# Issue order of GPSIMD work in the activation preparation of the chunked input projection

A Trainium2 kernel in Tile, reviewed for correctness before it was run.

## The reference

~~~python
import jax, jax.numpy as jnp
from jax import lax
import numpy as np
D_MODEL = 4096
BATCH = 1
SEQ = 256
DEPTH = 1
GRID_W = 64
CTX_LEN = 256
EXPAND = 2
MIX_W = EXPAND * D_MODEL
LRU_W = MIX_W // 2
POOL_W = MIX_W - LRU_W
LRU_HEADS = 16
LRU_HEAD_DIM = LRU_W // LRU_HEADS
CONV_W = 4
CONV_LEFT = 1
LRU_C = 8.0
POOL_WINDOWS = (2, 4, 8, 16)
POOL_GROUPS = len(POOL_WINDOWS)
POOL_GROUP_DIM = POOL_W // POOL_GROUPS
EPS = 1e-6
kernel_name = 'hybrid_rglru_pool_dit_block'
def rmsnorm(x, g):
    xf = x.astype(jnp.float32)
    y = xf * lax.rsqrt(jnp.mean(xf * xf, axis=-1, keepdims=True) + EPS) * g.astype(jnp.float32)
    return y.astype(x.dtype)
def modulate(h, shift, scale):
    return h * (1.0 + scale) + shift
def depthwise_conv(u, w, b):
    L = u.shape[1]
    up = jnp.pad(u, ((0, 0), (CONV_LEFT, CONV_W - 1 - CONV_LEFT), (0, 0)))
    y = b
    for k in range(CONV_W):
        y = y + up[:, k:k + L] * w[k]
    return y
def rglru_coeffs(u, lam, w_r, b_r, w_i, b_i):
    uf = u.astype(jnp.float32)
    Bn, L, _ = uf.shape
    uh = uf.reshape(Bn, L, LRU_HEADS, LRU_HEAD_DIM)
    r = jax.nn.sigmoid(jnp.einsum('blhi,hij->blhj', uh, w_r.astype(jnp.float32)).reshape(Bn, L, LRU_W) + b_r.astype(jnp.float32))
    i = jax.nn.sigmoid(jnp.einsum('blhi,hij->blhj', uh, w_i.astype(jnp.float32)).reshape(Bn, L, LRU_W) + b_i.astype(jnp.float32))
    log_a = (-LRU_C * jax.nn.softplus(-lam.astype(jnp.float32))) * r
    a = jnp.exp(log_a)
    b = jnp.sqrt(-jnp.expm1(2.0 * log_a)) * (i * uf)
    return a, b
def linear_scan(a, b, h0, reverse, return_seq):
    aT = jnp.swapaxes(a, 0, 1)
    bT = jnp.swapaxes(b, 0, 1)
    def step(h, ab):
        at, bt = ab
        h = at * h + bt
        return h, (h if return_seq else None)
    h_last, hs = lax.scan(step, h0, (aT, bT), reverse=reverse)
    return (jnp.swapaxes(hs, 0, 1) if return_seq else None), h_last
def rglru_branch(xa_lat, xa_ctx, conv_w, conv_b, lam, w_r, b_r, w_i, b_i, ctx_out):
    u_lat = depthwise_conv(xa_lat, conv_w, conv_b)
    u_ctx = depthwise_conv(xa_ctx, conv_w, conv_b)
    ys_lat, ys_ctx = [], []
    for d, reverse in enumerate((False, True)):
        a_c, b_c = rglru_coeffs(u_ctx, lam[d], w_r[d], b_r[d], w_i[d], b_i[d])
        h0 = jnp.zeros((u_ctx.shape[0], LRU_W), jnp.float32)
        hs_c, h_c = linear_scan(a_c, b_c, h0, reverse, ctx_out)
        a_l, b_l = rglru_coeffs(u_lat, lam[d], w_r[d], b_r[d], w_i[d], b_i[d])
        hs_l, _ = linear_scan(a_l, b_l, h_c, reverse, True)
        ys_lat.append(hs_l)
        ys_ctx.append(hs_c)
    y_lat = ys_lat[0] + ys_lat[1]
    y_ctx = (ys_ctx[0] + ys_ctx[1]) if ctx_out else None
    return y_lat, y_ctx
def centred_mean(v, w):
    L = v.shape[-2]
    left = w // 2
    right = w - 1 - left
    S = jnp.concatenate([jnp.zeros_like(v[..., :1, :]), lax.cumsum(v, axis=v.ndim - 2)], axis=-2)
    t = np.arange(L)
    lo = np.maximum(t - left, 0)
    hi = np.minimum(t + right, L - 1) + 1
    sums = jnp.take(S, jnp.asarray(hi), axis=-2) - jnp.take(S, jnp.asarray(lo), axis=-2)
    cnt = jnp.asarray((hi - lo).astype(np.float32))[:, None]
    return sums / cnt
def pool_branch(u, w_pool, b_pool, scale):
    uf = u.astype(jnp.float32)
    grp = uf.reshape(uf.shape[:-1] + (POOL_GROUPS, POOL_GROUP_DIM))
    outs = [centred_mean(grp[..., g, :], w) - grp[..., g, :] for g, w in enumerate(POOL_WINDOWS)]
    z = jnp.stack(outs, axis=-2)
    y = jnp.einsum('...gi,gij->...gj', z, w_pool.astype(jnp.float32)).reshape(uf.shape) + b_pool
    return y * scale
def layer(x, ctx, c, c_ctx, w_ada, b_ada, g_norm, w_in, conv_w, conv_b, lam,
          w_r, b_r, w_i, b_i, w_pool, b_pool, pool_scale, w_out, last):
    D = D_MODEL
    Bn, L, _ = x.shape
    rows = L // GRID_W
    ctx_out = not last
    mod = jax.nn.silu(c) @ w_ada + b_ada
    shift, scale, gate = jnp.split(mod, 3, axis=-1)
    h = modulate(rmsnorm(x, g_norm), shift[:, None], scale[:, None])
    proj = h @ w_in
    xa, xb, ga, gb = jnp.split(proj, [LRU_W, MIX_W, MIX_W + LRU_W], axis=-1)
    if ctx_out:
        mod_c = jax.nn.silu(c_ctx) @ w_ada + b_ada
        shift_c, scale_c, gate_c = jnp.split(mod_c, 3, axis=-1)
        hc = modulate(rmsnorm(ctx, g_norm), shift_c, scale_c)
        proj_c = hc @ w_in
    else:
        mod_c = jax.nn.silu(c_ctx) @ w_ada[:, :2 * D] + b_ada[:2 * D]
        shift_c, scale_c = jnp.split(mod_c, 2, axis=-1)
        hc = modulate(rmsnorm(ctx, g_norm), shift_c, scale_c)
        proj_c = hc @ w_in[:, :LRU_W]
    xa_c = proj_c[..., :LRU_W]
    ya, ya_c = rglru_branch(xa, xa_c, conv_w, conv_b, lam, w_r, b_r, w_i, b_i, ctx_out)
    yb = pool_branch(xb.reshape(Bn, rows, GRID_W, POOL_W), w_pool, b_pool, pool_scale).reshape(Bn, L, POOL_W)
    mixed = jnp.concatenate([ya * jax.nn.silu(ga.astype(jnp.float32)),
                             yb * jax.nn.silu(gb.astype(jnp.float32))], axis=-1).astype(x.dtype)
    x_new = (x + gate[:, None] * (mixed @ w_out)).astype(x.dtype)
    if ctx_out:
        _, xb_c, ga_c, gb_c = jnp.split(proj_c, [LRU_W, MIX_W, MIX_W + LRU_W], axis=-1)
        yb_c = pool_branch(xb_c, w_pool, b_pool, pool_scale)
        mixed_c = jnp.concatenate([ya_c * jax.nn.silu(ga_c.astype(jnp.float32)),
                                   yb_c * jax.nn.silu(gb_c.astype(jnp.float32))], axis=-1).astype(ctx.dtype)
        ctx_new = (ctx + gate_c * (mixed_c @ w_out)).astype(ctx.dtype)
    else:
        ctx_new = None
    return x_new, ctx_new
def setup_inputs(seed: int = 0) -> dict:
    key = jax.random.key(seed)
    ks = jax.random.split(key, 20)
    D = D_MODEL
    f32 = jnp.float32
    x = jax.random.normal(ks[0], (BATCH, SEQ, D), f32)
    c = jax.random.normal(ks[1], (BATCH, D), f32)
    ctx = jax.random.normal(ks[2], (BATCH, CTX_LEN, D), f32)
    c_ctx = jax.random.normal(ks[3], (D,), f32)
    w_ada = jax.random.normal(ks[4], (DEPTH, D, 3 * D), f32) * (0.5 * D ** -0.5)
    b_ada = 0.01 * jax.random.normal(ks[5], (DEPTH, 3 * D), f32)
    g_norm = 1.0 + 0.05 * jax.random.normal(ks[6], (DEPTH, D), f32)
    w_in = jax.random.normal(ks[7], (DEPTH, D, 2 * MIX_W), f32) * D ** -0.5
    conv_w = jax.random.normal(ks[8], (DEPTH, CONV_W, LRU_W), f32) * CONV_W ** -0.5
    conv_b = 0.01 * jax.random.normal(ks[9], (DEPTH, LRU_W), f32)
    a_target = jax.random.uniform(ks[10], (DEPTH, 2, LRU_W), f32, minval=0.9, maxval=0.999) ** (1.0 / LRU_C)
    lru_lambda = jnp.log(a_target) - jnp.log1p(-a_target)
    w_rgate = jax.random.normal(ks[11], (DEPTH, 2, LRU_HEADS, LRU_HEAD_DIM, LRU_HEAD_DIM), f32) * LRU_HEAD_DIM ** -0.5
    b_rgate = 0.01 * jax.random.normal(ks[12], (DEPTH, 2, LRU_W), f32)
    w_igate = jax.random.normal(ks[13], (DEPTH, 2, LRU_HEADS, LRU_HEAD_DIM, LRU_HEAD_DIM), f32) * LRU_HEAD_DIM ** -0.5
    b_igate = 0.01 * jax.random.normal(ks[14], (DEPTH, 2, LRU_W), f32)
    w_pool = jax.random.normal(ks[15], (DEPTH, POOL_GROUPS, POOL_GROUP_DIM, POOL_GROUP_DIM), f32) * POOL_GROUP_DIM ** -0.5
    b_pool = 0.01 * jax.random.normal(ks[16], (DEPTH, POOL_W), f32)
    pool_scale = 1.0 + 0.1 * jax.random.normal(ks[17], (DEPTH, POOL_W), f32)
    w_out = jax.random.normal(ks[18], (DEPTH, MIX_W, D), f32) * MIX_W ** -0.5
    g_final = 1.0 + 0.05 * jax.random.normal(ks[19], (D,), f32)
    return {'x': x, 'c': c, 'ctx': ctx, 'c_ctx': c_ctx, 'w_ada': w_ada, 'b_ada': b_ada,
            'g_norm': g_norm, 'w_in': w_in, 'conv_w': conv_w, 'conv_b': conv_b,
            'lru_lambda': lru_lambda, 'w_rgate': w_rgate, 'b_rgate': b_rgate,
            'w_igate': w_igate, 'b_igate': b_igate, 'w_pool': w_pool, 'b_pool': b_pool,
            'pool_scale': pool_scale, 'w_out': w_out, 'g_final': g_final}
def reference(x, c, ctx, c_ctx, w_ada, b_ada, g_norm, w_in, conv_w, conv_b, lru_lambda,
              w_rgate, b_rgate, w_igate, b_igate, w_pool, b_pool, pool_scale, w_out, g_final):
    for l in range(DEPTH):
        x, ctx = layer(x, ctx, c, c_ctx, w_ada[l], b_ada[l], g_norm[l], w_in[l], conv_w[l], conv_b[l],
                       lru_lambda[l], w_rgate[l], b_rgate[l], w_igate[l], b_igate[l],
                       w_pool[l], b_pool[l], pool_scale[l], w_out[l], last=(l == DEPTH - 1))
    return rmsnorm(x, g_final)
_drawn_inputs = setup_inputs
def setup_inputs(seed=0):
    import zlib
    import numpy as np
    out = dict(_drawn_inputs(seed))
    spreads = {}
    factors = {'b_ada': 2.9,
     'g_norm': 2.701,
     'conv_b': 4.109,
     'b_rgate': 64.0,
     'b_igate': 64.0,
     'b_pool': 8.0,
     'pool_scale': 4.641}
    for name, (base, spread) in spreads.items():
        noise = np.random.default_rng([zlib.crc32(name.encode()), seed]).standard_normal(out[name].shape)
        drawn = base * np.exp(spread * noise) if base else spread * noise
        out[name] = __import__('jax').numpy.asarray(drawn.astype(out[name].dtype))
    for name, factor in factors.items():
        out[name] = (out[name] * factor).astype(out[name].dtype)
    return out
~~~

## The kernel before

This version passed the check below.

~~~python
from contextlib import ExitStack
import concourse.bass as bass
import concourse.tile as tile
from concourse import mybir
from concourse._compat import with_exitstack
F32 = mybir.dt.float32
F32R = mybir.dt.float32r
AF = mybir.ActivationFunctionType
ALU = mybir.AluOpType
ADD, SUB, MUL = ALU.add, ALU.subtract, ALU.mult
P = 128
D = 4096
KT = D // P
T = 256
T2 = 2 * T
HEADS = 16
KEEP = 8
DELAY = 8
GATE3 = (0.08, 0.7)
GATE_FROM, GATE_END = 0.9, 0.99
SPILL_Y = 10
FETCH_X = 12
EPS = 1e-6
POOL_ADDS = 3
EARLY = 4
NPREP = 3
LAGS = (0, 4, 6, 8, 10)
LRU_SPAN = 91
RAWB, HIB, LOB = 9, 4, 3
LOOK = 5
LOOK_A = 4
X_STEP = 2
SHARES = (16, 4, 0, 0, 0, 0, 0, 0, 0)
CHUNKS = (2, 4, 4, 4, 4, 4, 4, 4, 2)
AHEAD = 22
AHEAD_FROM = 48 - AHEAD
SPILLS = 6
W = 1024
_VEC = {}
_n = 0
for _name, _cnt in (("b_ada", 96), ("g_norm", 32), ("conv_w", 128), ("conv_b", 32),
                    ("lam", 64), ("b_r", 64), ("b_i", 64), ("b_pool", 32),
                    ("pool_scale", 32), ("g_final", 32)):
    _VEC[_name] = (_n, _cnt)
    _n += _cnt
NVEC = _n
def spread(main, side, lo=0.0, hi=1.0):
    out, done, n = [], 0, len(main)
    a, b = lo * n, hi * n
    for i, m in enumerate(main):
        out.append(m)
        want = min(len(side), max(0, int((i + 1 - a) / (b - a) * len(side) + 1e-9)))
        while done < want:
            out.append(side[done])
            done += 1
    return out + side[done:]
@with_exitstack
def block_kernel(ctx, tc, xc, cvec, vecs, consts, w_ss, w_gate, w_xa, w_lat0, w_lat2, w_lat, w_pool, w_rec, w_out, out):
    nc = tc.nc
    act, dve, pe = nc.scalar, nc.vector, nc.tensor
    cpool = ctx.enter_context(tc.tile_pool(name="consts", bufs=1))
    spool = ctx.enter_context(tc.tile_pool(name="slots", bufs=62))
    tpool = ctx.enter_context(tc.tile_pool(name="temps", bufs=14))
    dram = ctx.enter_context(tc.tile_pool(name="spill", bufs=1, space=bass.MemoryType.DRAM))
    rawp = ctx.enter_context(tc.tile_pool(name="raw", bufs=RAWB))
    hip = ctx.enter_context(tc.tile_pool(name="hi", bufs=HIB))
    lop = ctx.enter_context(tc.tile_pool(name="lo", bufs=LOB))
    ps_mm = ctx.enter_context(tc.tile_pool(name="ps_mm", bufs=4, space=bass.MemoryType.PSUM))
    ps_2 = ctx.enter_context(tc.tile_pool(name="ps_2", bufs=2, space=bass.MemoryType.PSUM))
    def slot(name, dt=F32):
        return spool.tile([P, 512], dt, name=name, tag="s")
    def temp(name, dt=F32):
        return tpool.tile([P, 512], dt, name=name, tag="t")
    def mm_tile():
        return ps_mm.tile([P, 512], F32, name="mm", tag="mm")
    def wide_tile():
        return ps_2.tile([P, 1024], F32, name="wide", tag="wide")
    def load_raw(src):
        t = rawp.tile([P, W], F32, name="raw", tag="raw")[:, :src.shape[-1]]
        nc.sync.dma_start(out=t, in_=src)
        return t
    def load_w(src, eng=None):
        raw = load_raw(src)
        width = src.shape[-1]
        hi = hip.tile([P, W], F32R, name="hi", tag="hi")[:, :width]
        act.copy(out=hi, in_=raw)
        lo = lop.tile([P, W], F32R, name="lo", tag="lo")[:, :width]
        (eng or dve).tensor_tensor(out=lo, in0=raw, in1=hi.bitcast(F32), op=SUB)
        return hi, lo
    def run(events):
        queues = {}
        for kind, look in (("w", LOOK), ("a", LOOK_A)):
            queues[kind] = [[e for e in events if e[0] == kind], [], 0, look]
        for e in events:
            if e[0] == "s":
                e[1]()
                continue
            for kind in ("w", "a"):
                q = queues[kind]
                q[2] += e[0] == kind
                while len(q[1]) < min(len(q[0]), q[2] + q[3]):
                    n = q[0][len(q[1])]
                    q[1].append(load_w(n[1], n[3]) if kind == "w" else load_raw(n[1]))
            q = queues[e[0]]
            r, q[1][q[2] - 1] = q[1][q[2] - 1], None
            e[2](r)
    def W_(src, f, eng=None):
        return ("w", src, f, eng)
    def A_(src, f):
        return ("a", src, f)
    def S_(f):
        return ("s", f)
    def split(hi, lo, src):
        act.copy(out=hi, in_=src)
        dve.tensor_tensor(out=lo, in0=src, in1=hi.bitcast(F32), op=SUB)
    cst = cpool.tile([P, 276], F32, name="cst")
    nc.sync.dma_start(out=cst, in_=consts)
    ident = cst[:, 0:4]
    sel = cst[:, 4:20].rearrange("p (v m) -> p v m", v=4)
    inv_cnt = cst[:, 20:276].rearrange("p (g t) -> p g t", g=4)
    sc = temp("sc")[:, 0:2 * KT].rearrange("p (k v) -> p k v", v=2)
    nc.sync.dma_start(out=sc, in_=cvec)
    vec = cpool.tile([P, NVEC], F32, name="vec")
    ones = cpool.tile([P, P], F32, name="ones")
    nc.gpsimd.memset(ones, 1.0)
    def vcol(name, i):
        o = _VEC[name][0] + i
        return vec[:, o:o + 1]
    def vrange(name, a, b):
        o = _VEC[name][0]
        return vec[:, o + a:o + b]
    sig = temp("sig")[:, 0:2 * KT].rearrange("p (k v) -> p k v", v=2)
    act.activation(out=sig, in_=sc, func=AF.Sigmoid)
    sc6 = cpool.tile([P, KT, 6], F32, name="sc6")
    nc.gpsimd.memset(sc6, 0.0)
    dve.tensor_tensor(out=sc6[:, :, 2:4], in0=sc, in1=sig, op=MUL)
    act.activation(out=sig, in_=sig, func=AF.Sqrt)
    def rstd_of(ps, r):
        w = temp("rw")[:, 0:ps.shape[-1]]
        dve.tensor_scalar(out=ps, in0=ps, scalar1=1.0 / D, scalar2=EPS, op0=MUL, op1=ADD)
        act.activation(out=w, in_=ps, func=AF.Sqrt)
        dve.reciprocal(out=w, in_=w)
        dve.tensor_tensor(out=ps, in0=ps, in1=w, op=MUL)
        dve.tensor_tensor(out=ps, in0=ps, in1=w, op=MUL)
        dve.scalar_tensor_tensor(out=r, in0=ps, scalar=-3.0, in1=w, op0=ADD, op1=MUL)
    colA = cpool.tile([P, KT, 2], F32, name="colA")
    colB = cpool.tile([P, KT, 2], F32, name="colB")
    gate = cpool.tile([P, KT], F32, name="gate")
    b1, gn, gf = vrange("b_ada", 32, 64), vrange("g_norm", 0, 32), vrange("g_final", 0, 32)
    NC = len(CHUNKS)
    chunk_kt, ss_base, xa_base = [], [0], [0]
    k0 = 0
    for n in CHUNKS:
        chunk_kt.append((k0, n))
        k0 += n
        ss_base.append(ss_base[-1] + n * 8)
        xa_base.append(xa_base[-1] + n * 4)
    def take_rows(rows_ps, nv, width):
        rb = temp("rows")
        act.copy(out=rb[0:nv, :width], in_=rows_ps[0:nv, :width])
        return rb
    def to_cols(rb, nv, width, dst):
        cols = mm_tile()
        nb = width // P
        for b in range(nb):
            pe.matmul(out=cols[:, nv * b:nv * b + nv], lhsT=rb[0:nv, b * P:(b + 1) * P], rhs=ident[0:nv, 0:nv],
                      start=True, stop=True)
        dst(cols[:, 0:nv * nb].rearrange("p (b v) -> p b v", v=nv))
    def finish_mod(c, shift, scale):
        k0, n = chunk_kt[c]
        def b3(ap):
            return ap.unsqueeze(2).broadcast_to([P, n, 2])
        A, B = colA[:, k0:k0 + n, :], colB[:, k0:k0 + n, :]
        dve.tensor_tensor(out=B, in0=shift, in1=b3(vrange("b_ada", k0, k0 + n)), op=ADD)
        dve.tensor_tensor(out=A, in0=scale, in1=b3(b1[:, k0:k0 + n]), op=ADD)
        dve.tensor_tensor(out=A, in0=A, in1=b3(gn[:, k0:k0 + n]), op=MUL)
    def accumulate(raw, j, width, k, accs, nv, part, fins, first, last):
        seg = raw[:, j * width:(j + 1) * width]
        for v in range(nv):
            s = sc6[:, k, 2 + v:3 + v]
            if first:
                dve.tensor_scalar(out=accs[v][:, :width], in0=seg, scalar1=s, scalar2=None, op0=MUL)
            elif not last:
                dve.scalar_tensor_tensor(out=accs[v][:, :width], in0=seg, scalar=s, in1=accs[v][:, :width],
                                         op0=MUL, op1=ADD)
            else:
                for h in range(width // part):
                    fin = temp("fin")
                    cut = slice(h * part, (h + 1) * part)
                    dve.scalar_tensor_tensor(out=fin[:, :part], in0=seg[:, cut], scalar=s, in1=accs[v][:, cut],
                                             op0=MUL, op1=ADD)
                    fins[h, v] = fin
    def ada_units(c):
        k0, n = chunk_kt[c]
        part = n * P
        width = 2 * part
        per = W // width
        nt = KT // per
        shared = [i for i in range(nt) if (i + 1) * SHARES[c] // nt > i * SHARES[c] // nt]
        own = [i for i in range(nt) if i not in shared]
        total = len(shared) * per * 2 + (4 if own else 0)
        st = {"n": 0}
        def product(lhsT, rhs):
            if st["n"] == 0:
                st["rows"] = mm_tile()
            pe.matmul(out=st["rows"][0:4, :part], lhsT=lhsT, rhs=rhs, start=(st["n"] == 0), stop=(st["n"] == total - 1))
            st["n"] += 1
        def unit(i):
            def f(raw):
                for j in range(per):
                    k = i * per + j
                    if i in shared:
                        for h in range(2):
                            o = j * width + h * part
                            product(sc6[:, k, 2 - 2 * h:6 - 2 * h], raw[:, o:o + part])
                        continue
                    first = i == own[0] and j == 0
                    if first:
                        st["accs"] = [wide_tile(), wide_tile()]
                        st["fin"] = {}
                    accumulate(raw, j, width, k, st["accs"], 2, part, st["fin"], first, i == own[-1] and j == per - 1)
            return A_(w_ss[ss_base[c] + i], f)
        def rows():
            for m in range(4 if own else 0):
                product(sel[:, m, :], st["fin"][m // 2, m % 2][:, :part])
            st["rb"] = take_rows(st["rows"], 4, part)
        def cols():
            to_cols(st["rb"], 4, part, lambda cols: finish_mod(c, cols[:, :, 0:2], cols[:, :, 2:4]))
        return [unit(i) for i in range(nt)], S_(rows), S_(cols)
    def gate_units(grp):
        st = {}
        def unit(k):
            def f(raw):
                if k == 0:
                    st["accs"] = [wide_tile()]
                    st["fin"] = {}
                accumulate(raw, 0, W, k, st["accs"], 1, 512, st["fin"], k == 0, k == KT - 1)
            return A_(w_gate[grp, k], f)
        def rows():
            r = mm_tile()
            for h in range(2):
                pe.matmul(out=r[0:2, :], lhsT=sel[:, h, 0:2], rhs=st["fin"][h, 0], start=(h == 0), stop=(h == 1))
            st["rb"] = take_rows(r, 2, 512)
        def cols():
            o = grp * 8
            def dst(cols):
                g = gate[:, o:o + 8].rearrange("p (h b) -> p b h", h=2)
                bias = vrange("b_ada", 64 + o, 64 + o + 8).rearrange("p (h b) -> p b h", h=2)
                dve.tensor_tensor(out=g, in0=cols, in1=bias, op=ADD)
            to_cols(st["rb"], 2, 512, dst)
        return [unit(k) for k in range(KT)], S_(rows), S_(cols)
    hT = [None] * KT
    hc = [None] * KT
    def prep_h(k):
        def f():
            x = xt[k]
            if k >= CHUNKS[0]:
                nc.gpsimd.tensor_tensor(out=x, in0=x, in1=rstd, op=MUL)
            h = mm_tile()
            for v in range(2):
                cut = slice(v * T, (v + 1) * T)
                act.activation(out=h[:, cut], in_=x[:, cut], func=AF.Identity, scale=colA[:, k, v:v + 1],
                               bias=colB[:, k, v:v + 1])
            hi, lo = temp("hhi", F32R), temp("hlo", F32R)
            split(hi, lo, h)
            hc[k] = (hi, lo)
            xt[k] = None
        return S_(f)
    def load_x(k):
        def f():
            xt[k] = slot("x")
            act.dma_start(out=xt[k], in_=xc[k])
        return S_(f)
    def keep_h(k):
        def f():
            hi, lo = hc[k]
            t = slot("hT", F32R)
            act.copy(out=t[:, 0:T], in_=hi.bitcast(F32)[:, 0:T])
            act.copy(out=t[:, T:T2], in_=lo.bitcast(F32)[:, 0:T])
            hT[k] = t
            hc[k] = None
        return S_(f)
    acc = [None] * 32
    xa_sp = [None] * (2 * KEEP) + [dram.tile([P, 512], F32, name=f"xa_sp{o}") for o in range(2 * KEEP, 32)]
    ya_sp = [dram.tile([P, 512], F32, name=f"ya_sp{h}") for h in range(HEADS)]
    def xa_units(c):
        k0, n = chunk_kt[c]
        per = W // n // P
        def unit(i):
            def f(w):
                hi, lo = (t.rearrange("p (k m) -> p k m", k=n) for t in w)
                for j in range(per):
                    o = i * per + j
                    ps = mm_tile()
                    for k in range(n):
                        a, b = hc[k0 + k]
                        wh, wl = hi[:, k, j * P:(j + 1) * P], lo[:, k, j * P:(j + 1) * P]
                        pe.matmul(out=ps, lhsT=wh, rhs=a, start=(k == 0), stop=False)
                        pe.matmul(out=ps, lhsT=wh, rhs=b, start=False, stop=False)
                        pe.matmul(out=ps, lhsT=wl, rhs=a, start=False, stop=(k == n - 1))
                    if c == 0:
                        acc[o] = slot("acc")
                        act.copy(out=acc[o], in_=ps)
                    elif c < NC - 1 and o % 4 < POOL_ADDS:
                        part = temp("part")
                        act.copy(out=part, in_=ps)
                        nc.gpsimd.tensor_tensor(out=acc[o], in0=acc[o], in1=part, op=ADD)
                    else:
                        dve.tensor_tensor(out=acc[o], in0=ps, in1=acc[o], op=ADD)
                    if c == NC - 1 and o >= 2 * KEEP:
                        nc.sync.dma_start(out=xa_sp[o], in_=acc[o])
                        acc[o] = None
            return W_(w_xa[xa_base[c] + i], f, nc.gpsimd)
        return [unit(i) for i in range(32 // per)]
    ahead = [None] * AHEAD
    ahead_sp = [dram.tile([P, 512], F32, name=f"ahead{b}") for b in range(AHEAD)]
    def ahead_units():
        def unit(i):
            def f(w):
                hi, lo = (t.rearrange("p (b k m) -> p b k m", b=2, k=2) for t in w)
                for b in range(2):
                    blk = 2 * i + b
                    ahead[blk] = slot("ahead")
                    for j in range(2):
                        ps = mm_tile()[:, 0:T]
                        m = slice(j * P, (j + 1) * P)
                        for k in range(2):
                            hh, hl = (t[:, 0:T] for t in hc[k])
                            pe.matmul(out=ps, lhsT=hi[:, b, k, m], rhs=hh, start=(k == 0), stop=False)
                            pe.matmul(out=ps, lhsT=hi[:, b, k, m], rhs=hl, start=False, stop=False)
                            pe.matmul(out=ps, lhsT=lo[:, b, k, m], rhs=hh, start=False, stop=(k == 1))
                        act.copy(out=ahead[blk][:, j * T:(j + 1) * T], in_=ps)
            return W_(w_lat0[i], f, nc.gpsimd)
        return [unit(i) for i in range(AHEAD // 2)]
    def spill_ahead(blk):
        def f():
            act.dma_start(out=ahead_sp[blk], in_=ahead[blk])
            ahead[blk] = None
        return S_(f)
    s_neg = cpool.tile([P, 64], F32, name="s_neg")
    s_half = cpool.tile([P, 64], F32, name="s_half")
    def softplus():
        lam = vrange("lam", 0, 64)
        wk = temp("spw")
        neg, ab, sp, sn, q, q2, p = (wk[:, i * 64:(i + 1) * 64] for i in range(7))
        dve.tensor_scalar(out=neg, in0=lam, scalar1=-1.0, scalar2=None, op0=MUL)
        dve.tensor_tensor(out=ab, in0=lam, in1=neg, op=ALU.max)
        act.activation(out=sp, in_=ab, func=AF.Sigmoid)
        act.activation(out=sn, in_=ab, func=AF.Sigmoid, scale=-1.0)
        dve.scalar_tensor_tensor(out=q, in0=sp, scalar=2.0, in1=sn, op0=MUL, op1=ADD)
        dve.reciprocal(out=q, in_=q)
        dve.tensor_tensor(out=q, in0=q, in1=sn, op=MUL)
        dve.tensor_tensor(out=q2, in0=q, in1=q, op=MUL)
        dve.tensor_scalar(out=p, in0=q2, scalar1=2.0 / 19, scalar2=2.0 / 17, op0=MUL, op1=ADD)
        for m in (15, 13, 11, 9, 7, 5, 3, 1):
            dve.tensor_tensor(out=p, in0=p, in1=q2, op=MUL)
            dve.tensor_scalar(out=p, in0=p, scalar1=2.0 / m, scalar2=None, op0=ADD)
        dve.tensor_tensor(out=p, in0=p, in1=q, op=MUL)
        dve.tensor_scalar(out=neg, in0=neg, scalar1=0.0, scalar2=None, op0=ALU.max)
        dve.tensor_tensor(out=p, in0=p, in1=neg, op=ADD)
        dve.tensor_scalar(out=s_neg, in0=p, scalar1=-8.0, scalar2=None, op0=MUL)
        dve.tensor_scalar(out=s_half, in0=p, scalar1=4.0, scalar2=None, op0=MUL)
    ada = [ada_units(c) for c in range(NC)] + [([],)]
    xt = []
    first = ada[0][0] + list(ada[0][1:])
    def first_unit():
        e = first.pop(0)
        if e[0] == "s":
            e[1]()
        else:
            e[2](load_raw(e[1]))
    for k in range(KT):
        t = slot("x")
        nc.sync.dma_start(out=t, in_=xc[k])
        xt.append(t if k < CHUNKS[0] + CHUNKS[1] else None)
        if k == 0:
            ssq = temp("ssq")
            act.activation(out=ssq, in_=t, func=AF.Square)
        else:
            sq = temp("sq")
            act.activation(out=sq, in_=t, func=AF.Square)
            dve.tensor_tensor(out=ssq, in0=ssq, in1=sq, op=ADD)
        if k == 1:
            nc.sync.dma_start(out=vec, in_=vecs)
            dve.tensor_scalar(out=b1, in0=b1, scalar1=1.0, scalar2=None, op0=ADD)
            dve.tensor_scalar(out=gn, in0=gn, scalar1=-0.5, scalar2=None, op0=MUL)
            dve.tensor_scalar(out=gf, in0=gf, scalar1=-0.5, scalar2=None, op0=MUL)
        if k % X_STEP == X_STEP - 1 and len(first) > 2:
            first_unit()
    stat = mm_tile()
    pe.matmul(out=stat, lhsT=ones, rhs=ssq, start=True, stop=True)
    rstd = slot("rstd")
    rstd_of(stat, stat)
    for k in range(CHUNKS[0]):
        dve.tensor_tensor(out=xt[k], in0=xt[k], in1=stat, op=MUL)
    act.copy(out=rstd, in_=stat)
    while first:
        first_unit()
    events = [prep_h(k) for k in range(CHUNKS[0])]
    early = 0
    for c in range(NC):
        main = xa_units(c)
        if c == 0:
            main = spread(main, ahead_units())
        if c == NC - 1:
            events.append(S_(softplus))
        if c + 1 < NC:
            k1, n1 = chunk_kt[c + 1]
            preps = [prep_h(k) for k in range(k1, k1 + n1)]
            au, ar, ac = ada[c + 1]
            au = au[early:]
            nxt = ada[c + 2][0]
            cut = len(nxt) // (EARLY if c > 0 else 2 * EARLY)
            lag = [nxt[cut * LAGS[i] // 10:cut * LAGS[i + 1] // 10] for i in range(4)]
            keeps = [keep_h(k) for k in range(chunk_kt[c][0], k1)]
            if c > 0:
                side = [spill_ahead(b) for b in range((c - 1) * SPILLS, min(AHEAD, c * SPILLS))]
                loads = [load_x(k) for k in range(k1, k1 + n1)]
                main = spread(main, spread(side, loads, 0.2, 1.0) if side else loads, 0.0, 0.6)
            events += spread(main, au + lag[0] + [ar] + lag[1] + [ac] + lag[2] + preps[:NPREP] + lag[3]) + keeps + preps[NPREP:]
            early = cut
        else:
            events += main + [keep_h(k) for k in range(chunk_kt[c][0], KT)]
    def lru_pieces(h):
        st = {}
        def conv(j):
            def f():
                if j == 0:
                    st["u"], st["hi"], st["lo"], st["ya"] = [], [], [], slot("ya")
                ct = 2 * h + j
                x = acc[ct]
                if x is None:
                    x = slot("xa")
                    nc.sync.dma_start(out=x, in_=xa_sp[ct])
                u = temp("u")
                act.activation(out=u, in_=x, func=AF.Identity, scale=vcol("conv_w", 32 + ct), bias=vcol("conv_b", ct))
                x3 = x.rearrange("p (s t) -> p s t", s=2)
                u3 = u.rearrange("p (s t) -> p s t", s=2)
                for tap, dst, src in ((0, slice(1, T), slice(0, T - 1)),
                                      (2, slice(0, T - 1), slice(1, T)),
                                      (3, slice(0, T - 2), slice(2, T))):
                    dve.scalar_tensor_tensor(out=u3[:, :, dst], in0=x3[:, :, src], scalar=vcol("conv_w", tap * 32 + ct),
                                             in1=u3[:, :, dst], op0=MUL, op1=ADD)
                hi, lo = temp("uhi", F32R), temp("ulo", F32R)
                split(hi, lo, u)
                st["u"].append(u)
                st["hi"].append(hi)
                st["lo"].append(lo)
            return S_(f)
        def gates(d):
            def f(w):
                wh, wl = (t.rearrange("p (g k m) -> p g k m", g=2, k=2) for t in w)
                st["ps"] = []
                for jo in range(2):
                    ps = wide_tile()
                    m = slice(jo * P, (jo + 1) * P)
                    for g in range(2):
                        o = ps[:, g * 512:(g + 1) * 512]
                        for k in range(2):
                            pe.matmul(out=o, lhsT=wh[:, g, k, m], rhs=st["hi"][k], start=(k == 0), stop=False)
                            pe.matmul(out=o, lhsT=wh[:, g, k, m], rhs=st["lo"][k], start=False, stop=False)
                            pe.matmul(out=o, lhsT=wl[:, g, k, m], rhs=st["hi"][k], start=False, stop=(k == 1))
                    st["ps"].append(ps)
            return W_(w_rec[h, d], f)
        def sigm(d, jo):
            def f():
                if jo == 0:
                    st["r"], st["i"], st["t"] = [], [], []
                ps = st["ps"][jo]
                col = d * 32 + 2 * h + jo
                r, i = temp("r"), temp("i")
                act.activation(out=r, in_=ps[:, 0:512], func=AF.Sigmoid, bias=vcol("b_r", col))
                act.activation(out=i, in_=ps[:, 512:1024], func=AF.Sigmoid, bias=vcol("b_i", col))
                dve.tensor_tensor(out=i, in0=i, in1=st["u"][jo], op=MUL)
                st["r"].append(r)
                st["i"].append(i)
            return S_(f)
        def expo(d):
            def f():
                for jo in range(2):
                    col = d * 32 + 2 * h + jo
                    t, r = temp("t"), st["r"][jo]
                    st["t"].append(t)
                    act.activation(out=t, in_=r, func=AF.Tanh, scale=s_half[:, col:col + 1])
                for jo in range(2):
                    col = d * 32 + 2 * h + jo
                    r = st["r"][jo]
                    act.activation(out=r, in_=r, func=AF.Exp, scale=s_neg[:, col:col + 1])
            return S_(f)
        def root(d):
            def f():
                for t in st["t"]:
                    act.activation(out=t, in_=t, func=AF.Sqrt)
            return S_(f)
        def scan(d, jo):
            def f():
                a, b, y = st["r"][jo], st["i"][jo], st["t"][jo]
                dst = st["ya"][:, jo * T:(jo + 1) * T]
                dve.scalar_tensor_tensor(out=y, in0=a, scalar=1.0, in1=y, op0=ADD, op1=MUL)
                dve.tensor_tensor(out=b, in0=b, in1=y, op=MUL)
                if d == 0:
                    dve.tensor_tensor_scan(out=y[:, T:T2], data0=a[:, T:T2], data1=b[:, T:T2], initial=0.0,
                                           op0=MUL, op1=ADD)
                    dve.tensor_tensor_scan(out=dst, data0=a[:, 0:T], data1=b[:, 0:T],
                                           initial=y[:, T2 - 1:T2], op0=MUL, op1=ADD)
                else:
                    dve.tensor_tensor_scan(out=y[:, ::-1], data0=a[:, ::-1], data1=b[:, ::-1], initial=0.0,
                                           op0=MUL, op1=ADD)
                    dve.tensor_tensor(out=dst, in0=dst, in1=y[:, 0:T], op=ADD)
                    if jo == 1:
                        nc.sync.dma_start(out=ya_sp[h], in_=st["ya"])
            return S_(f)
        def post(d):
            return [sigm(d, 0), sigm(d, 1), expo(d), root(d), scan(d, 0), scan(d, 1)]
        return [conv(0), conv(1)], [gates(0)] + post(0) + [gates(1)], post(1)
    def fold(ps, dst):
        tmp = temp("fold")
        act.copy(out=tmp[:, 0:T], in_=ps[:, T:T2])
        a, b = ps[:, 0:T], tmp[:, 0:T]
        if len(dst.shape) == 3:
            a = a.rearrange("p (r t) -> p r t", r=4)
            b = b.rearrange("p (r t) -> p r t", r=4)
        dve.tensor_tensor(out=dst, in0=a, in1=b, op=ADD)
    def block_units(srcs, rhs, evac, k0=0):
        st = {}
        ng = len(srcs)
        n0 = srcs[0].shape[-1] // 256
        def unit(i):
            def f(w):
                if i == 0:
                    st["ps"] = [mm_tile(), mm_tile()]
                n = n0 if i == 0 else 4
                base = k0 + (n0 + 4 * (i - 1) if i else 0)
                hi, lo = (t.rearrange("p (k m) -> p k m", k=n) for t in w)
                for j in range(2):
                    ps = st["ps"][j]
                    for k in range(n):
                        a = rhs[base + k]
                        first = i == 0 and k == 0
                        last = i == ng - 1 and k == n - 1
                        m = slice(j * P, (j + 1) * P)
                        pe.matmul(out=ps, lhsT=hi[:, k, m], rhs=a, start=first, stop=False)
                        pe.matmul(out=ps[:, 0:T], lhsT=lo[:, k, m], rhs=a[:, 0:T], start=False, stop=last)
                    if i == ng - 1:
                        evac(j, ps)
            return W_(srcs[i], f)
        return [unit(i) for i in range(ng)]
    yb = [None] * 16
    ya = [None] * 16
    pads = []
    def make_pads():
        for i in range(2):
            p = slot("pad")[:, 0:320].rearrange("p (r t) -> p r t", r=4)
            nc.gpsimd.memset(p, 0.0)
            pads.append(p)
    def pool_units(g):
        units = []
        z = [None] * 8
        win = 2 << g
        def evac_x(ct):
            def f(j, ps):
                pad = pads[j]
                mid = pad[:, :, 8:72]
                fold(ps, mid)
                cur, n, step = pad, 80, 1
                while step < win:
                    nxt = slot("pl")[:, 0:320].rearrange("p (r t) -> p r t", r=4)
                    n -= step
                    dve.tensor_tensor(out=nxt[:, :, 0:n], in0=cur[:, :, 0:n], in1=cur[:, :, step:step + n], op=ADD)
                    cur = nxt
                    step *= 2
                zf = slot("zf")[:, 0:T].rearrange("p (r t) -> p r t", r=4)
                o = 8 - win // 2
                cnt = inv_cnt[:, g:g + 1, :].broadcast_to([P, 4, 64])
                dve.tensor_tensor(out=zf, in0=cur[:, :, o:o + 64], in1=cnt, op=MUL)
                dve.tensor_tensor(out=zf, in0=zf, in1=mid, op=SUB)
                zz = slot("z", F32R)
                split(zz[:, 0:T], zz[:, T:T2], zf.rearrange("p r t -> p (r t)"))
                z[ct + j] = zz
            return f
        def evac_y(blk):
            def f(j, ps):
                ct = g * 8 + blk * 2 + j
                if j == 0:
                    yb[ct // 2] = slot("yb")
                dst = yb[ct // 2][:, j * T:(j + 1) * T]
                fold(ps, dst)
                dve.tensor_scalar(out=dst, in0=dst, scalar1=vcol("b_pool", ct), scalar2=vcol("pool_scale", ct),
                                  op0=ADD, op1=MUL)
            return f
        for blk in range(4):
            units += block_units([w_lat[g * 4 + blk, i] for i in range(8)], hT, evac_x(2 * blk))
        prods = []
        for blk in range(4):
            prods += block_units([w_pool[g, blk, i] for i in range(2)], z, evac_y(blk))
        return units, prods
    def gated_units(base, ymix, spilled):
        units = []
        early = {}
        def fetch(blk):
            def f():
                early[blk] = temp("early")
                nc.sync.dma_start(out=early[blk], in_=ahead_sp[base + blk - AHEAD_FROM])
            return S_(f)
        def evac(blk):
            def f(j, ps):
                if j == 0 and spilled is not None:
                    ymix[blk] = slot("ya2") if blk < 12 else temp("ya3")
                    nc.sync.dma_start(out=ymix[blk], in_=spilled[blk])
                v, s = temp("gv"), temp("gs")
                fold(ps, v[:, 0:T])
                if blk in early:
                    dve.tensor_tensor(out=v[:, 0:T], in0=v[:, 0:T], in1=early[blk][:, j * T:(j + 1) * T], op=ADD)
                act.activation(out=s[:, 0:T], in_=v[:, 0:T], func=AF.Sigmoid)
                dst = ymix[blk][:, j * T:(j + 1) * T]
                dve.tensor_tensor(out=v[:, 0:T], in0=v[:, 0:T], in1=s[:, 0:T], op=MUL)
                dve.tensor_tensor(out=dst, in0=dst, in1=v[:, 0:T], op=MUL)
            return f
        for blk in range(16):
            e = base + blk - AHEAD_FROM
            if e < 0:
                units += block_units([w_lat[base + blk, i] for i in range(8)], hT, evac(blk))
            else:
                srcs = [w_lat2[e]] + [w_lat[base + blk, i] for i in range(1, 8)]
                u = block_units(srcs, hT, evac(blk), 2)
                units += u[:4] + [fetch(blk)] + u[4:]
        return units
    main, late = [], []
    for g in range(4):
        units, prods = pool_units(g)
        main += units[:DELAY] + late + units[DELAY:]
        late = prods
    units = gated_units(16, yb, None)
    main += units[:DELAY] + late + units[DELAY:] + gated_units(32, ya, ya_sp)
    rec = []
    prev = []
    for h in range(HEADS):
        conv, mid, post = lru_pieces(h)
        rec += conv + prev + mid
        prev = post
    rec += prev
    events.append(S_(make_pads))
    events += rec[:2]
    both = spread(main, rec[2:], 0.0, LRU_SPAN / 100)
    gu, gr, gc = gate_units(0)
    both = spread(both, gu, GATE_FROM, GATE_END)
    events += both[:-4] + [gr] + both[-4:-1] + [gc] + both[-1:]
    mix = [None] * 64
    def make_mix(n):
        def f():
            src = (yb + ya)[n]
            for j in range(2):
                t = slot("mix", F32R) if n < 30 else temp("mix2", F32R)
                split(t[:, 0:T], t[:, T:T2], src[:, j * T:(j + 1) * T])
                mix[2 * n + j] = t
        return S_(f)
    sums = {}
    ys = []
    y_sp = [dram.tile([P, 512], F32, name=f"y_sp{b}") for b in range(SPILL_Y)]
    def out_evac(blk):
        def f(j, ps):
            ct = 2 * blk + j
            y = ys[blk][:, j * T:(j + 1) * T]
            v = temp("ov")[:, 0:T]
            fold(ps, v)
            dve.scalar_tensor_tensor(out=y, in0=v, scalar=gate[:, ct:ct + 1], in1=y, op0=MUL, op1=ADD)
            if ct == 0:
                sums["s"] = temp("ssum")[:, 0:T]
                act.activation(out=sums["s"], in_=y, func=AF.Square)
            else:
                act.activation(out=v, in_=y, func=AF.Square)
                if ct < 30:
                    dve.tensor_tensor(out=sums["s"], in0=sums["s"], in1=v, op=ADD)
                else:
                    sums[ct] = v
            act.activation(out=y, in_=y, func=AF.Identity, scale=gf[:, ct:ct + 1])
            if j == 1 and blk < SPILL_Y:
                act.dma_start(out=y_sp[blk], in_=ys[blk])
        return f
    def fetch_x(blk):
        def f():
            xr = temp("xr")
            nc.sync.dma_start(out=xr.rearrange("p (k t) -> p k t", k=2),
                              in_=xc[2 * blk:2 * blk + 2, :, 0:T].rearrange("k p t -> p k t"))
            ys.append(xr)
        return S_(f)
    def warm_sqrt():
        t = temp("warm")[:, 0:1]
        act.activation(out=t, in_=ones[:, 0:1], func=AF.Sqrt)
    events += [make_mix(n) for n in range(4)] + [S_(warm_sqrt)]
    main = [block_units([w_out[blk, i] for i in range(16)], mix, out_evac(blk)) for blk in range(16)]
    for blk in range(16):
        main[blk].insert(FETCH_X, fetch_x(blk))
    pair = [u for two in zip(main[0], main[1]) for u in two]
    main = spread(pair, [make_mix(n) for n in range(4, 32)], 0.0, 28 / 32) + [u for m in main[2:] for u in m]
    side, held = [], []
    for grp in range(1, 4):
        gu, gr, gc = gate_units(grp)
        side += gu[:2] + held[:1] + gu[2:4] + held[1:] + gu[4:]
        held = [gr, gc]
    side += held
    events += spread(main, side, GATE3[0], GATE3[1])
    run(events)
    for blk in range(SPILL_Y):
        ys[blk] = slot("y")
        nc.sync.dma_start(out=ys[blk], in_=y_sp[blk])
    stat = mm_tile()
    for i, part in enumerate((sums["s"], sums[30], sums[31])):
        pe.matmul(out=stat[:, 0:T], lhsT=ones, rhs=part, start=(i == 0), stop=(i == 2))
    rf = temp("rf")[:, 0:T]
    rstd_of(stat[:, 0:T], rf)
    for blk in range(16):
        y = ys[blk].rearrange("p (k t) -> p k t", k=2)
        dve.tensor_tensor(out=y, in0=y, in1=rf.unsqueeze(1).broadcast_to([P, 2, T]), op=MUL)
        nc.sync.dma_start(out=out[2 * blk:2 * blk + 2].rearrange("k p t -> p k t"), in_=y)
def _cols(v):
    import numpy as np
    return np.ascontiguousarray(np.asarray(v).reshape(-1, P).T)
def _tiles(w, kt, cols):
    import numpy as np
    k, n = w.shape
    return w.reshape(k // (kt * P), kt, P, n // cols, cols).transpose(3, 0, 2, 1, 4)
def layout(i):
    import numpy as np
    a = {k: np.asarray(v) for k, v in i.items()}
    x, ctx = a["x"][0], a["ctx"][0]
    xc = np.concatenate([x.T.reshape(KT, P, T), ctx.T.reshape(KT, P, T)], axis=2)
    cvec = np.stack([_cols(a["c"][0]), _cols(a["c_ctx"])], axis=2)
    vecs = np.concatenate([_cols(a["b_ada"][0]), _cols(a["g_norm"][0]), _cols(a["conv_w"][0]), _cols(a["conv_b"][0]),
                           _cols(a["lru_lambda"][0]), _cols(a["b_rgate"][0]), _cols(a["b_igate"][0]),
                           _cols(a["b_pool"][0]), _cols(a["pool_scale"][0]), _cols(a["g_final"])], axis=1)
    consts = np.zeros((P, 276), np.float32)
    for v in range(4):
        consts[v, v] = 1.0
        consts[:, 4 + 5 * v] = 1.0
    t = np.arange(64)
    for g in range(4):
        w = 2 << g
        lo = np.maximum(t - w // 2, 0)
        hi = np.minimum(t + w - 1 - w // 2, 63) + 1
        consts[:, 20 + g * 64:20 + (g + 1) * 64] = (np.float32(1.0) / (hi - lo).astype(np.float32))[None, :]
    w_ada, w_in, w_o = a["w_ada"][0], a["w_in"][0], a["w_out"][0]
    ss, xa = [], []
    k0 = 0
    for n in CHUNKS:
        c0, c1 = k0 * P, (k0 + n) * P
        wd = n * P
        s = np.stack([w_ada[:, c0:c1], w_ada[:, D + c0:D + c1]], axis=1)
        per = W // (2 * wd)
        ss.append(s.reshape(KT // per, per, P, 2 * wd).transpose(0, 2, 1, 3).reshape(-1, P, W))
        xa.append(_tiles(w_in[c0:c1, 0:D], n, W // n).reshape(-1, P, W))
        k0 += n
    w_ss = np.concatenate(ss)
    w_xa = np.concatenate(xa)
    w_gate = np.ascontiguousarray(w_ada[:, 2 * D:].reshape(KT, P, 4, W).transpose(2, 0, 1, 3))
    lat = np.empty((48, 8, P, W), np.float32)
    for n, (c0, c1) in enumerate(((D, 2 * D), (3 * D, 4 * D), (2 * D, 3 * D))):
        lat[n * 16:(n + 1) * 16] = _tiles(w_in[:, c0:c1], 4, 256).reshape(16, 8, P, W)
    ahead = lat[AHEAD_FROM:, 0].reshape(AHEAD, P, 4, 256)
    lat0 = ahead[:, :, 0:2].reshape(AHEAD // 2, 2, P, 512).transpose(0, 2, 1, 3).reshape(AHEAD // 2, P, W)
    lat2 = ahead[:, :, 2:4].reshape(AHEAD, P, 512)
    pool = np.stack([_tiles(a["w_pool"][0, g], 4, 256).reshape(4, 2, P, W) for g in range(4)])
    rec = np.stack([a["w_rgate"][0], a["w_igate"][0]], axis=2)
    rec = np.ascontiguousarray(rec.reshape(2, 16, 2, 2, P, 256).transpose(1, 0, 4, 2, 3, 5)).reshape(16, 2, P, W)
    wo = np.concatenate([w_o[D:], w_o[:D]], axis=0)
    wo = np.ascontiguousarray(_tiles(wo, 4, 256)).reshape(16, 16, P, W)
    r = dict(xc=xc, cvec=cvec, vecs=vecs, consts=consts, w_ss=w_ss, w_gate=w_gate, w_xa=w_xa, w_lat0=lat0, w_lat2=lat2, w_lat=lat,
             w_pool=pool, w_rec=rec, w_out=wo)
    return {k: np.ascontiguousarray(v) for k, v in r.items()}
def kernel(**inputs):
    import numpy as np
    import concourse.bacc as bacc
    from concourse.bass_utils import run_bass_kernel_spmd
    nc = bacc.Bacc("TRN2", target_bir_lowering=False, num_devices=1, dynamic_dma_scratch_size=1024)
    arrays, args = {}, []
    for name, a in layout(inputs).items():
        arrays["in_" + name] = a
        args.append(nc.dram_tensor("in_" + name, a.shape, mybir.dt.from_np(a.dtype), kind="ExternalInput").ap())
    out = nc.dram_tensor("out_0", (KT, P, T), F32, kind="ExternalOutput").ap()
    with tile.TileContext(nc) as tc:
        block_kernel(tc, *args, out)
    r = run_bass_kernel_spmd(nc, [arrays], core_ids=[0])
    y = np.asarray(r.results[0]["out_0"])
    return np.ascontiguousarray(y.reshape(D, T).T).reshape(1, T, D)
~~~

## The change

In `prep_h`, every activation tile after the first chunk is multiplied by the RMS statistic `rstd` on GPSIMD before the ScalarE modulation and the hi/lo split. GPSIMD also makes the low halves of the projection weights and adds part of the partial sums, so the scheduler is free to move the multiply among that work. The change wraps the multiply in `tc.keep_in_program_order`, so that it issues where the code places it. The arithmetic, tiles and data flow stay as they were.

~~~diff
--- before.py
+++ after.py
@@ -254,9 +254,9 @@
     def prep_h(k):
         def f():
             x = xt[k]
             if k >= CHUNKS[0]:
-                nc.gpsimd.tensor_tensor(out=x, in0=x, in1=rstd, op=MUL)
+                tc.keep_in_program_order(nc.gpsimd.tensor_tensor(out=x, in0=x, in1=rstd, op=MUL))
             h = mm_tile()
             for v in range(2):
                 cut = slice(v * T, (v + 1) * T)
                 act.activation(out=h[:, cut], in_=x[:, cut], func=AF.Identity, scale=colA[:, k, v:v + 1],
~~~

## The check

The check is the build for the chip, then a run in the instruction-level simulator with its race detector on. The run must end, and the outputs must be finite and agree with the reference within bounds. The ways it can end:

A. it passes
B. a data race: two accesses to the same memory (SBUF, PSUM or DRAM) that nothing orders, a PSUM bank conflict among them
C. a semaphore race: a wait that different increments can meet, or an increment or clear that is not ordered with a wait and can change what the wait sees
D. deadlock or hang: instructions wait on each other for ever, whether the build finds the cycle, the simulator stops, or the run times out
E. NaN or inf turns up in an output or on the way
F. wrong values: finite, but they differ from the reference by more than the check allows
G. a read of memory that was never written or still holds another tile's data, or an access out of bounds
H. the build refuses the kernel: no space, an operand or instruction that the hardware rules do not allow, or a check of the builder such as low-precision accumulation
I. the chip stops the program with an error

## The review, before the run

The change touches no operand, so the risk lies in the ordering edges it adds on GPSIMD. No code shown defines `keep_in_program_order`. The plain reading is that the multiply may not pass GPSIMD instructions traced before it. A weaker reading orders only the marked multiplies among themselves.

**Work traced before the multiply (least trust).** GPSIMD also runs the low-half subtraction, because `xa_units` and `ahead_units` pass `nc.gpsimd` to `W_`. `run` traces loads ahead: `while len(q[1]) < min(len(q[0]), q[2] + q[3])` with `LOOK = 5`. Before unit n's matmuls are traced, the subtractions for units up to n+5 have been traced. The low pool has `LOB = 3` slots and the high pool has `HIB = 4`. The lookahead therefore exceeds the pools, and the old version relied on later ready work passing blocked subtractions.

**The boundary between chunks 0 and 1.** `CHUNKS = (2, 4, ...)`, so chunk 1 holds k = 2..5. With `NPREP = 3`, the preparations of k = 2, 3, 4 are spread among chunk 0's units. `+ keeps + preps[NPREP:]` puts k = 5 after the last unit.

Let N be the last weight unit of chunk 0's group, which has 8 projection units and 11 ahead units. Before N's matmuls, the loads through N+5 have been traced. All five of those belong to chunk 1, which has 16 units.
- lo(N+1), lo(N+2) and lo(N+3) can hold the three low slots.
- lo(N+4) needs lo(N+1) released, so unit N+1's matmuls must finish.
- Unit N+1 loops `for k in range(n)` with n = 4 and reads `hc[k0 + 3]`, which is `hc[5]`.
- `hc[5]` comes from `split(hi, lo, h)`, which follows the modulation and the GPSIMD multiply of k = 5.
- That multiply is traced after lo(N+4) and lo(N+5). If it must stay behind them, it waits for lo(N+4).

The cycle closes: multiply(5) → lo(N+4) → release of lo(N+1) → matmuls of N+1 → hc[5] → multiply(5). The unmarked multiply escaped because it could go before the blocked lo(N+4). The same pattern recurs at each later four-wide chunk, whose fourth preparation also follows the loads. The final two-wide chunk has no tail preparation.

The hardware would not rescue such an order: the Trainium skill's TensorE page describes GPSIMD as strict FIFO per Q7 core. A slot cycle like this is found at build, before any value exists.

**The weaker reading.** The marked multiplies are already traced in increasing k, and `load_x(k)` precedes `prep_h(k)`. A chain among them closes no cycle, and the kernel would pass.

**Checked and safe**
- `x` is written by the load, multiplied in place and then read by `act.activation`. These are tracked dependencies, and an extra order cannot remove them.
- `rstd` is written by `act.copy(out=rstd, in_=stat)` before the preparations of k ≥ 2. k = 0 and 1 use `stat` directly on VectorE.
- The multiply's operands are both `[P, 512]` F32 in SBUF. GPSIMD touches no PSUM here; the partial add goes through `part`.
- PSUM use is four one-bank `mm` tiles and two two-bank `wide` tiles, 8 banks in all, unchanged.
- Semaphores are generated, with no manual counts. An ordering edge on one engine adds no shared increment.
- No tile shape, pool size, index, initial value or numeric step changes.
- The wrapper's return value is unused. A missing method or refused argument would fail the build for another reason.

Chances: A 32%, B 1%, C 1%, D 55%, E 1%, F 1%, G 1%, H 7%, I 1%.

Forecast: D.

## The result

The version deadlocked.

~~~text
DeadlockException: Deadlock detected!
Tile lo_1303 (needed by I-1304, InstTensorTensor from kernel.py::88) is waiting for a slot of tag 'lo' (without tag= or offset=, a tile's tag is its name) of pool 'lo' (bufs=3); all of that tag's slots are held by lo_1147, lo_1195, lo_1251.
Tile hi_1355 (needed by I-1356, InstTensorCopy from kernel.py::86) is waiting for a slot of tag 'hi' (without tag= or offset=, a tile's tag is its name) of pool 'hi' (bufs=4); all of that tag's slots are held by hi_1145, hi_1193, hi_1249, hi_1301.
Tile raw_1767 (needed by I-1768, InstDMACopy from kernel.py::80) is waiting for a slot of tag 'raw' (without tag= or offset=, a tile's tag is its name) of pool 'raw' (bufs=9); all of that tag's slots are held by raw_1299, raw_1353, raw_1405, raw_1479, raw_1530, raw_1579, raw_1630, raw_1680, raw_1731.
If the tiles on a line above must be live at the same time, raise bufs= for their tag or give some of them another tag.
  line 780, in kernel: with tile.TileContext(nc) as tc:
~~~

## The repair

A later version passed the same check. Against the failing version:

~~~diff
--- before.py
+++ after.py
@@ -85,8 +85,11 @@
         hi = hip.tile([P, W], F32R, name="hi", tag="hi")[:, :width]
         act.copy(out=hi, in_=raw)
         lo = lop.tile([P, W], F32R, name="lo", tag="lo")[:, :width]
-        (eng or dve).tensor_tensor(out=lo, in0=raw, in1=hi.bitcast(F32), op=SUB)
+        ins = (eng or dve).tensor_tensor(out=lo, in0=raw, in1=hi.bitcast(F32), op=SUB)
+        if eng is not None:
+            lo_ins.append(ins)
         return hi, lo
+    lo_ins, used = [], [0]
     def run(events):
         queues = {}
         for kind, look in (("w", LOOK), ("a", LOOK_A)):
@@ -255,7 +258,8 @@
         def f():
             x = xt[k]
             if k >= CHUNKS[0]:
-                tc.keep_in_program_order(nc.gpsimd.tensor_tensor(out=x, in0=x, in1=rstd, op=MUL))
+                with tc.issue_after(lo_ins[used[0] - 1].ins):
+                    nc.gpsimd.tensor_tensor(out=x, in0=x, in1=rstd, op=MUL)
             h = mm_tile()
             for v in range(2):
                 cut = slice(v * T, (v + 1) * T)
@@ -288,6 +292,7 @@
         per = W // n // P
         def unit(i):
             def f(w):
+                used[0] += 1
                 hi, lo = (t.rearrange("p (k m) -> p k m", k=n) for t in w)
                 for j in range(per):
                     o = i * per + j
@@ -317,6 +322,7 @@
     def ahead_units():
         def unit(i):
             def f(w):
+                used[0] += 1
                 hi, lo = (t.rearrange("p (b k m) -> p b k m", b=2, k=2) for t in w)
                 for b in range(2):
                     blk = 2 * i + b
~~~

## Which parts matter

Each of these was run through the same check:

- only the part of the repair at lines 88 to 90 (from `(eng or dve).tensor_tensor(out=lo, in0=raw, in1=hi.bitcast(F32), op=SU`) of the failing version: deadlocked, as before
- the repair without its part at lines 258 to 258 (from `tc.keep_in_program_order(nc.gpsimd.tensor_tensor(out=x, in0=x, in1=rst`) of the failing version: deadlocked, as before
- the repair without its part at lines 291 to 291 (from `hi, lo = (t.rearrange("p (k m) -> p k m", k=n) for t in w)`) of the failing version: passed the check
- the repair without its part at lines 320 to 320 (from `hi, lo = (t.rearrange("p (b k m) -> p b k m", b=2, k=2) for t in w)`) of the failing version: passed the check

## Why

The fault is the wrapper on the multiply, `tc.keep_in_program_order(nc.gpsimd.tensor_tensor(out=x, in0=x, in1=rstd, op=MUL))`. It pins the multiply behind weight work that `run` traces ahead of its use.

**Where the tiles belong.** Count weight units from 0. Chunk 0 has 8 projection and 11 ahead units, so units 0 to 18. Processing unit u first traces the load of unit u+5 (`LOOK = 5`). A load takes six numbers: three tiles and three instructions.

The end of chunk 0, from load 23 to load 24, costs:
- 6 for the load and 34 for ahead unit 18;
- 8+8 for the preparations of k = 3 and 4, and 4 for one ada unit;
- 6 for two `keep_h` and 8 for the preparation of k = 5.

That is 74, the gap from raw_1405 to raw_1479. The four hi gaps before it (48, 56, 52, 54) and raw_1353 to raw_1405 (52) match the same count for units 13 to 17. So lo_1147, lo_1195 and lo_1251 belong to units 18, 19 and 20, lo_1303 to unit 21, and hi_1355 to unit 22.

**Code order.** `spread` puts 41 side events among 19 units. After unit 17, `int` of 18·41/19 gives 38, so side event 37, `prep_h(2)`, stands between units 17 and 18. The order is:
1. the subtractions of units 18 to 22, I-1304 (unit 21) among them;
2. the multiply for k = 2, I-1397 by the same count;
3. `h = mm_tile()` and its activation;
4. unit 18's matmuls into later `mm` tiles.

**The cycle.**
- The multiply must stay behind I-1304, which waits for a lo slot.
- The oldest holder, lo_1147, is released by unit 18's matmuls.
- Those write `mm` tiles that come after `h` in the code, and tiles of one tag are first written in code order. `h` has to be written first.
- `h` is written from `x`, after the multiply.

Unit 18 reads only `hc[0]` and `hc[1]` and has no GPSIMD work beyond its own subtraction, so the `mm` order is what holds it. Without that order the cycle would close one unit later: lo of unit 22 needs unit 19, which reads `hc[2]`. The hi line follows from the same stall. On the raw line, raw_1299 and raw_1353 are held because units 21 and 22 cannot finish their split. In the unmarked version the multiply could pass the blocked subtraction.

**The repair.** The replacement at line 258 removes the fault. `with tc.issue_after(lo_ins[used[0] - 1].ins):` ties the multiply to the subtraction of the last unit already consumed in code order, load 17 here, instead of to lookahead loads. This is a cure, because the edge that closed the cycle is gone.

The repair without line 258 deadlocked, and lines 88 to 90 alone deadlocked. Those lines only supply the list and the counter that line 258 reads. Each `used[0] += 1` can be dropped singly: the count falls, and the edge points to an earlier subtraction. With both dropped, the index would be -1, the newest traced subtraction, and the deadlock should return (not run). The version before the change shows that no order at all also passes.

**Not settled.** The definition of `keep_in_program_order` is not printed, and the message names neither the multiply nor an `mm` tile. The `mm` link is inferred from unit 18 being the stuck unit.

## On a chip

The build refuses the kernel, so nothing reaches a chip. If this order were emitted, it should hang there too: the Trainium skill's TensorE page ("TensorE: Matmul & The Clock Gate") describes GPSIMD as strict FIFO per Q7 core, so a multiply queued behind a subtraction that waits on that multiply's own result could never issue (not run).

## The review in hindsight

The forecast was right. The deciding step was comparing the lookahead with the pools: "The lookahead therefore exceeds the pools, and the old version relied on later ready work passing blocked subtractions."

The cycle it drew is not the one that stopped the build. It placed the fault at the tail preparation, k = 5, with units 19 to 21 holding the low slots. The tool's holders count out to units 18, 19 and 20, with unit 21 waiting.

It noted that the preparations of k = 2, 3, 4 "are spread among chunk 0's units" but did not test them. The multiply for k = 2 is already traced after the subtraction of unit 22. That subtraction needs a slot behind unit 19, which reads `hc[2]`.

It also closed PSUM with "8 banks in all, unchanged". It counted capacity and not the first-write order of tag `mm`, through which, by the inference above, `h = mm_tile()` in `prep_h` holds back unit 18's matmuls.

## What to carry to other kernels

When an instruction is pinned to program order, list what the code traces before it on that engine, lookahead loads included, and ask whether any of them waits for a slot that only work after the pinned instruction can free. A lookahead deeper than its pool (`LOOK = 5` against `LOB = 3`) works only while the later work that freeing its slots depends on may pass the blocked load. Follow the order of shared tags as well as data, since a unit that reads none of the pinned result can still stand behind it. If order is wanted, one choice is to tie the instruction to something already consumed in code order, as the passing version does; put the same question to that edge too.
